# A change to a kernel

A Trainium2 kernel in raw Bass. Each change is traced through the code before it is run; then its result is given, and at the end why.

## The inputs

From the reference program:

~~~python
D_MODEL = 1024
BATCH = 1
SEQ = 512
DEPTH = 1
EPS = 1e-6
HG_HEADS = 8
HG_DK = 128
HG_DV = D_MODEL // HG_HEADS
HG_KW = HG_HEADS * HG_DK
HG_VW = HG_HEADS * HG_DV
HG_CHUNK = 32
CONV_WIDTH = D_MODEL
CONV_K = 31
IN_SIZES = (HG_KW, HG_KW, HG_VW, HG_VW, CONV_WIDTH, CONV_WIDTH, D_MODEL, D_MODEL)
IN_SPLITS = tuple(int(s) for s in np.cumsum(IN_SIZES)[:-1])
N_IN = sum(IN_SIZES)
PEER_HEADS = 8
PEER_NKEYS = 128
PEER_EXPERTS = PEER_NKEYS * PEER_NKEYS
PEER_DQ = 256
PEER_TOPK = 16
PEER_BLOCK = 128
DEPTH_2 = 2
N_MIXERS = 3
HEAD_DIM = 64
BLOCK = 128
D_FF = 4 * D_MODEL
A_HEADS = D_MODEL // HEAD_DIM
A_GROUPS = ((128, 1, 6), (512, 4, 5), (2048, 16, 5))
B_HEADS = D_MODEL // (2 * HEAD_DIM)
C_HEADS = D_MODEL // HEAD_DIM
C_KV_HEADS = 4
C_GROUP = C_HEADS // C_KV_HEADS
GRID_W = 64
ROPE_THETA = 10000.0
AXIS_ROPE_DIM = HEAD_DIM // 2
NUM_BUCKETS = 32
REL_MAX_DISTANCE = 1024
REL_BIAS_HEADS = A_HEADS
_drawn_inputs = setup_inputs
def setup_inputs(seed=0):
    out = dict(first_inputs(seed))
    for name, value in second_inputs(seed + 1).items():
        if name != "x":
            out[name + "_2"] = value
    return out
def setup_inputs(seed=0):
    import zlib
    import numpy as np
    out = dict(_drawn_inputs(seed))
    spreads = {}
    factors = {'ada_b': 2.876,
     'norm1_g': 6.731,
     'hg_norm_g': 8.0,
     'conv_b': 7.927,
     'conv_ln_g': 8.0,
     'conv_ln_b': 8.0,
     'norm2_g': 6.133,
     'norm_mix_g_2': 4.848,
     'norm_final_g_2': 8.237,
     'b_lambda_2': 4.903,
     'b_subln_g_2': 46.441,
     'norm_mlp_g_2': 3.424}
    for name, (base, spread) in spreads.items():
        noise = np.random.default_rng([zlib.crc32(name.encode()), seed]).standard_normal(out[name].shape)
        drawn = base * np.exp(spread * noise) if base else spread * noise
        out[name] = jnp.asarray(drawn.astype(out[name].dtype))
    for name, factor in factors.items():
        out[name] = (out[name] * factor).astype(out[name].dtype)
    return out
~~~

## The kernel

This version passes the check below. Parts that the changes do not touch are left out, as marked.

~~~python
from contextlib import ExitStack, contextmanager
import numpy as np
import concourse.bass as bass
from concourse import mybir
from concourse.alu_op_type import AluOpType as ALU
P = 128
T = 512
D = 1024
KT = D // P
TT = T // P
EPS = 1e-6
HEADS = 8
# ... lines 13 to 25 left out
BANKS = 4
Q_ADA1, Q_HEADS, Q_GATES, Q_WA, Q_WB, Q_WOUT, Q_WQ, Q_PEER = 0, 2, 6, 14, 15, 16, 17, 19
# ... lines 28 to 30 left out
N_SPLIT = 8 * (Q_END - Q_HEADS) - WHOLE
COLS = {}
# ... lines 33 to 39 left out
RS_NORM = (0, 10, 11, 12, 13, 14, 23, 24)
# ... lines 41 to 54 left out
    def done(self, ins):
        self.mark(ins)
        self.wait()
# ... lines 58 to 66 left out
def build(nc, panels, xT, cols, consts, lmask, keysT, oh, rel, blam, outT, gdram, adram, btab, strips_dram):
# ... lines 68 to 71 left out
    v_, s_, g_, t_ = nc.vector, nc.scalar, nc.gpsimd, nc.tensor
    ctx = ExitStack()
    with ctx:
# ... lines 75 to 83 left out
        ps = ctx.enter_context(nc.psum_tensor("ps", [P, 8, 512], F32))
# ... lines 85 to 89 left out
        sq, sq_r = both("sq", [P, KT, T])
# ... lines 91 to 94 left out
        ones = sb("ones", [P, P])
        act_out = sb("act_out", [P, 1, T])
        rbs = sb("rbs", [35, 16])
        ada = sb("ada", [P, 48])
# ... lines 99 to 139 left out
        soff = view(at + 10240, 2, 6, P)
# ... lines 141 to 169 left out
        vtok = view(8192, TT, D)
# ... lines 171 to 173 left out
        qs = sq[:, 3:5, :]
        ks = sq[:, 5:7, :]
# ... lines 176 to 194 left out
        act_step, dve_step, pool_step = sem("act_step"), sem("dve_step"), sem("pool_step")
        setup = sem("setup")
        sq_ready, u_ready = sem("sq_ready"), sem("u_ready")
# ... lines 198 to 200 left out
        tab_done, tab_sb, tab_dram = sem("tab_done"), sem("tab_sb"), sem("tab_dram")
        lb_sem = sem("lb_sem")
        f_ready, lf_ready, b_ready, ek_ready = sem("f_ready"), sem("lf_ready"), sem("b_ready"), sem("ek_ready")
        off_ready, off_done, soff_ready = sem("off_ready"), sem("off_done"), sem("soff_ready")
# ... lines 205 to 209 left out
        m_ready, lnsq_ready, upre = sem("m_ready"), sem("lnsq_ready"), sem("upre")
        shifted = sem("shifted")
# ... lines 212 to 235 left out
        @block.sync
        def _(sp):
            for j in range(RING):
                sp.dma_start(ring[:, j], panels[j]).then_inc(w_slot[j], 16)
            with sp.Fori(0, 8 * Q_END // RING - 1) as i:
                for j in range(RING):
                    sp.wait_ge(gemm_done, i * RING + (j + 1))
                    sp.dma_start(ring[:, j], panels[i * RING + (RING + j)]).then_inc(w_slot[j], 16)
            sp.wait_ge(u_ready, 72)
            sp.dma_start(outT, sq[:]).then_inc(out_done, 16)
            sp.wait_ge(out_done, 16)
        @block.tensor
        def _(pe):
            not_split = [8 * Q_HEADS]
            def start_panel(q8, j, split, unit=8):
                if unit == 4:
                    pe.wait_ge(lo_ready, q8 * 4 + (j + 1 - not_split[0]))
                    pe.wait_ge(bank_free[j], q8 * 1 + 0)
                    return
                if split:
                    pe.wait_ge(lo_ready, q8 * 8 + (j + 1 - not_split[0]))
                else:
                    pe.wait_ge(w_slot[j % RING], q8 * 32 + 16 * (j // RING + 1))
                if not (isinstance(q8, int) and q8 * 2 + j // BANKS == 0):
                    pe.wait_ge(bank_free[j % BANKS], q8 * 2 + j // BANKS)
            def panel(q8, j, x, n=T, unit=8):
                split = isinstance(x, tuple)
                start_panel(q8, j, split, unit)
                out = ps[:, j % BANKS, 0:n]
                for k in range(KT):
                    if split:
                        wh, wl = (w[:, j % RING, k, :] for w in (high_w, ring_r))
                        xh, xl = (part[:, k, :] for part in x)
                        t_.matmul(out, wh, xh, start=(k == 0), stop=False)
                        t_.matmul(out, wh, xl, start=False, stop=False)
                        last = t_.matmul(out, wl, xh, start=False, stop=(k == KT - 1))
                    else:
                        last = t_.matmul(out, ring[:, j % RING, k, :], x[:, k, 0:n], start=(k == 0), stop=(k == KT - 1))
                last.then_inc(gemm_done, 1)
            def panel_tok(q8, j, x):
                start_panel(q8, j, True)
                for tt in range(TT):
                    out = ps[:, j % BANKS, tt * P:(tt + 1) * P]
                    for k in range(KT):
                        wh, wl = (w[:, j % RING, k, :] for w in (high_w, ring_r))
                        xh, xl = (part[:, k, tt * P:(tt + 1) * P] for part in x)
                        t_.matmul(out, xh, wh, start=(k == 0), stop=False)
                        t_.matmul(out, xl, wh, start=False, stop=False)
                        last = t_.matmul(out, xh, wl, start=False, stop=(k == KT - 1))
                last.then_inc(gemm_done, 1)
            def stat(idx, tiles, ready, at):
                if idx:
                    pe.wait_ge(rs_ms, idx)
                for k, tile in enumerate(tiles):
                    pe.wait_ge(ready, at + k + 1)
                    last = t_.matmul(ps[:, 4, :], ones[:], tile, start=(k == 0), stop=(k == len(tiles) - 1))
                last.then_inc(stat_done, 1)
            def norm(r):
                stat(RS_NORM[r], [sq[:, k, :] for k in range(KT)], sq_ready, KT * r)
                pe.wait_ge(u_ready, KT * (r + (2 if r else 1)))
            pe.wait_ge(c_in, 16 * 6)
            for tab in range(2):
                for half in range(2):
# ... lines 299 to 310 stand in the diff
                pe.wait_ge(off_ready, h * 1 + 1)
                t_.matmul(ps[:, 5, 0:P], koff[:, 0, :], qoff[:, 0, :], start=True, stop=True)
                t_.matmul(ps[:, 5, P:2 * P], koff[:, 2, :], qoff[:, 3, :], start=True, stop=True).then_inc(off_done, 1)
                t_.matmul(ps[:, 6, 0:2 * P], koff[:, 3, :], qoff[:, 1:3, :], start=True, stop=True)
                t_.matmul(ps[:, 6, 2 * P:4 * P], koff[:, 1, :], qoff[:, 1:3, :], start=True, stop=True).then_inc(off_done, 1)
            def head_level(h, hh, n):
                bank = 7 if n % 2 == 0 else 5
                if n == 1:
                    pe.wait_ge(soff_ready, h * 2 + 1)
                elif n >= 2:
                    pe.wait_ge(lvl_evac, h * 8 + n)
                if n < 7:
                    pe.wait_ge(x_ready, h * 7 + (n + 1))
                for tt in range(TT):
                    if n < 7:
                        a = b = sq[:, n, tt * P:(tt + 1) * P]
                    else:
                        a, b = kb[:, hh, tt * P:(tt + 1) * P], qb[:, hh, tt * P:(tt + 1) * P]
                    last = t_.matmul(ps[:, bank, tt * P:(tt + 1) * P], a, b, start=True, stop=True)
                last.then_inc(lvl_done, 1)
            PAIRS = {(0, 1): 0, (2, 3): 1, (0, 2): 2, (0, 3): 3, (1, 2): 4, (1, 3): 5}
            def head_pv(h, hh):
                pe.wait_ge(soff_ready, h * 2 + 2)
                pe.wait_ge(lvl_evac, h * 8 + 9)
                for j in range(TT):
                    for i in range(j + 1):
                        S = sd[:, hh, j, :] if i == j else soff[:, hh, PAIRS[i, j], :]
                        last = t_.matmul(ps[:, 6, j * P:(j + 1) * P], vb[:, hh, i, :], S, start=(i == 0), stop=(i == j))
                last.then_inc(v_free, 1)
            def head_stat(h):
                pe.wait_ge(rs_ms, h * 1 + RS_HEAD)
                pe.wait_ge(osq_ready, h * 1 + 1)
                t_.matmul(ps[:, 4, :], ones[:], osq[:], start=True, stop=True).then_inc(stat_done, 1)
            def head_gemm(q8, j0, n):
                if n == 2:
                    panel_tok(q8, j0 + 2, (uT_r, ulo))
                else:
                    panel(q8, j0 + n, (uT_r, ulo))
            def head_step(h, hh, q8n, jn, nxt=True, before=True):
                if nxt:
                    head_gemm(q8n, jn, 0)
                    head_gemm(q8n, jn, 1)
                head_off(h)
                head_level(h, hh, 0)
                if before:
                    head_stat(h - 1 if isinstance(h, int) else h + (-1))
                head_level(h, hh, 1)
                if nxt:
                    head_gemm(q8n, jn, 2)
                for n in (2, 3, 4):
                    head_level(h, hh, n)
                if nxt:
                    head_gemm(q8n, jn, 3)
                for n in (5, 6, 7):
                    head_level(h, hh, n)
                head_pv(h, hh)
            for n in range(4):
                head_gemm(Q_HEADS, 0, n)
            head_step(0, 0, Q_HEADS, 4, before=False)
            with pe.Fori(0, HEADS // 2 - 1) as i:
                head_step(i * 2 + 1, 1, i + (Q_HEADS + 1), 0)
                head_step(i * 2 + 2, 0, i + (Q_HEADS + 1), 4)
            head_step(7, 1, None, None, nxt=False)
            head_stat(7)
            pe.wait_ge(u_ready, 2 * KT)
# ... lines 376 to 382 left out
            for k in range(KT):
                pe.wait_ge(cv_ready, k + 1)
                last = t_.matmul(ps[:, 5, :], ones[:], cv[:, k, :], start=(k == 0), stop=(k == KT - 1))
            last.then_inc(mean_done, 1)
            pe.wait_ge(in_ready, KT)
            for j in range(KT):
                if j == 4:
                    stat(RS_LN, [sq[:, k, :] for k in range(KT)], lnsq_ready, 0)
# ... lines 391 to 397 left out
            norm(1)
# ... lines 399 to 464 left out
            norm(2)
            def attention(s, r, q_qkv, q_wo):
                a = att[s]
                norm(r)
# ... lines 469 to 507 left out
                def bstat(u):
                    pe.wait_ge(rs_ms, u * 1 + RS_B)
                    pe.wait_ge(bsq_ready, u * 1 + 1)
                    t_.matmul(ps[:, 7, :], ones[:], sq[:, 0, :], start=True, stop=True).then_inc(stat_done, 1)
# ... lines 512 to 527 left out
                    values(7, 1, 0, 14, 0)
                    values(7, 1, 1, 15, 1)
                    pe.wait_ge(al_ready, 1)
                    for g in range(3):
                        for qt in range(TT):
                            last = t_.matmul(ps[:, g, qt * P:(qt + 1) * P], wg[:, g, qt:qt + 1].to_broadcast([P, P]), ident,
                                             start=True, stop=True)
                    last.then_inc(alb_done, 1)
                else:
                    logits(0, 0, 0)
                    logits(0, 0, 1)
                    with pe.Fori(0, 3) as i:
                        logits(i * 2 + 1, 1, 0)
                        logits(i * 2 + 1, 1, 1)
                        values(None, 0, 0, i * 2, 0)
                        bstat(i * 2)
                        logits(i * 2 + 2, 0, 0)
                        logits(i * 2 + 2, 0, 1)
                        values(None, 1, 0, i * 2 + 1, 0)
                        bstat(i * 2 + 1)
                    logits(7, 1, 0)
                    logits(7, 1, 1)
                    values(None, 0, 0, 6, 0)
                    bstat(6)
                    values(None, 1, 0, 7, 0)
                    bstat(7)
                pe.wait_ge(a["oT_ready"], 8)
                for j in range(8):
                    panel(q_wo, j, (uT_r, qT_r))
            attention(0, 3, Q_QKV_A, Q_WO_A)
            norm(4)
            hidden(1, Q_MLP_A, 4)
            attention(1, 5, Q_QKV_B, Q_WO_B)
            norm(6)
            hidden(2, Q_MLP_B, 4)
            norm(7)
        LAST = {1: Q_WOUT, 2: Q_PEER + 31, 4: Q_WO_A, 5: Q_MLP_A + 7, 6: Q_WO_B, 7: Q_MLP_B + 7}
        @block.scalar
        def _(act):
            S = Steps(act, act_step)
            for dst, src in ((cc[:], cols), (cst[:], consts), (ohs, oh), (rbs[:], rel), (lm, lmask),
                             (lam, blam)):
                act.dma_start(dst, src).then_inc(c_in, 16)
            act.dma_start(hT[:], xT).then_inc(x_in, 16)
            def taken(q8, j):
                act.wait_ge(gemm_done, q8 * 8 + (j + 1))
            def high(q8, j):
                if isinstance(q8, int) and 8 * q8 + j >= 8 * Q_END:
                    return
                act.wait_ge(w_slot[j % RING], q8 * 32 + 16 * (j // RING + 1))
                s_.activation(high_w[:, j % RING], ring[:, j % RING], ACT.Copy).then_inc(hi_ready, 1)
            def root(idx):
                act.wait_ge(rs_ms, idx + 1)
                s_.activation(sr[:], ms[:], ACT.Sqrt).then_inc(rs_sqrt, 1)
            def norm(r):
                if r:
                    act.wait_ge(stat_done, RS_NORM[r])
                else:
                    act.wait_ge(x_in, 16)
                for k in range(KT):
                    if r == 3:
                        act.wait_ge(u_ready, KT * 3 + k + 1)
                    elif r:
# ... lines 591 to 601 stand in the diff
            for n in range(4):
                s_.activation(gtab[:, n // 2, (n % 2) * 512:(n % 2) * 512 + 512], ps[0:16, 4 + n, :], ACT.Copy).then_inc(tab_sb, 1)
            act.wait_ge(tab_sb, 4)
# ... lines 605 to 616 stand in the diff
            def head_out(t):
                act.wait_ge(v_free, t * 1 + 3)
                act.wait_ge(og_ready, t * 1 + 2)
                s_.activation(ob[:], ps[:, 6, :], ACT.Copy).then_inc(o_copied, 1)
                act.wait_ge(o_copied, t * 1 + 2)
                s_.activation(osq[:], ob[:], ACT.Square).then_inc(osq_ready, 1)
            def head_root(t):
                act.wait_ge(rs_ms, t * 1 + (RS_HEAD + 1))
                s_.activation(sr[:], ms[:], ACT.Sqrt).then_inc(rs_sqrt, 1)
            def head(h, hh, q8, ahead, before=True):
                j0 = 4 * hh
                taken(q8, j0)
                act.wait_ge(f_ready, h * 1 + 1)
                act.wait_ge(og_ready, h * 1 + 1)
                s_.activation(eb[:], ps[:, 0, :], ACT.Exp, scale=-1.0).then_inc(bank_free[0], 1)
                taken(q8, j0 + 1)
                s_.activation(qb[:, hh, :], ps[:, 1, :], ACT.Copy).then_inc(bank_free[1], 1)
                taken(q8, j0 + 2)
                s_.activation(vb[:, hh], ps[:, 2, :].rearrange("p (a b) -> p a b", a=TT), ACT.Copy).then_inc(bank_free[2], 1)
                taken(q8, j0 + 3)
                s_.activation(gb[:, hh, :], ps[:, 3, :], ACT.Silu).then_inc(bank_free[3], 1)
                if ahead >= 1:
                    for j in (2, 3):
                        high(q8, j0 + 4 + j)
                act.wait_ge(f_ready, h * 1 + 2)
                s_.activation(lf[:], fb[:], ACT.Ln).then_inc(lf_ready, 1)
                act.wait_ge(b_ready, h * 1 + 1)
                s_.activation(eq[:, P:T], bb[:, P:T], ACT.Exp)
                for n in range(3):
                    s_.activation(ek[:, n * P:(n + 1) * P], bb[:, n * P:(n + 1) * P], ACT.Exp, scale=-1.0,
                                  bias=bb[:, n * P + P - 1:n * P + P])
                s_.activation(small[:, 40:42], bb[:, 2 * P - 1:3 * P:P], ACT.Exp).then_inc(ek_ready, 1)
# ... lines 649 to 655 stand in the diff
                if ahead >= 2:
# ... lines 657 to 666 stand in the diff
                head(i * 2 + 2, 0, i + (Q_HEADS + 1), 2)
            head(5, 1, Q_HEADS + 2, 2)
            head(6, 0, Q_HEADS + 3, 1)
            head(7, 1, Q_HEADS + 3, 0)
            head_out(7)
            head_root(7)
            with act.Fori(0, KT) as i:
                q8 = i + Q_GATES
                taken(q8, 0)
                act.wait_ge(bank_free[1], q8 * 2)
                s_.activation(sg[:, 0, :], ps[:, 0, :], ACT.Sigmoid).then_inc(bank_free[0], 1)
                n = 0
                for j in range(2, 8):
                    taken(q8, j)
                    if j in (3, 5):
                        dst = sga if j == 3 else sgb
                        s_.activation(dst[:, bass.ds(i, 1), :], ps[:, j % BANKS, :], ACT.Sigmoid).then_inc(bank_free[j % BANKS], 1)
                    else:
                        s_.activation(ada[:, bass.ds(i * 4 + (16 + n), 1)], ps[:, j % BANKS, 0:1], ACT.Identity,
                                      bias=cc[:, bass.ds(i * 4 + (COLS["ada_b"] + 16 + n), 1)]).then_inc(bank_free[j % BANKS], 1)
                        n += 1
            for j in range(3):
                high(Q_WA, j)
            act.wait_ge(stat_done, RS_LN)
            for k in range(KT):
                act.wait_ge(xc_ready, k + 1)
                s_.activation(sq[:, k, :], cv[:, k, :], ACT.Square).then_inc(lnsq_ready, 1)
                if k in (3, 5, 7):
                    taken(Q_WA, (k - 3) // 2)
                    high(Q_WA, (k - 3) // 2 + 3)
            for j in range(3, 6):
                if j == 4:
                    root(RS_LN)
                taken(Q_WA, j)
                high(Q_WA, j + 3)
            for j in range(6, 8):
                taken(Q_WA, j)
                high(Q_WA, j + 3)
            for k in range(KT):
                act.wait_ge(cvn_ready, k + 1)
                s_.activation(cv[:, k, :], cv[:, k, :], ACT.Silu, bias=col("ln_b", k)).then_inc(cvs_ready, 1)
            for q in (Q_WB, Q_WOUT):
                for j in range(KT):
                    taken(q, j)
                    high(q, j + 3)
            norm(1)
            for j in range(16):
                taken(Q_WQ, j)
                s_.activation(qpeer[:, j, :], ps[:, j % BANKS, :], ACT.Copy).then_inc(bank_free[j % BANKS], 1)
                high(Q_WQ, j + 3)
            act.dma_start(ky, keysT).then_inc(ky_in, 16)
            act.wait_ge(tab_dram, 16)
            act.dma_start(strips_dram, bass.AP(tensor=btab.tensor, offset=P - 1, ap=[[1024, 2 * A_HEADS], [-1, P], [1, STRIP]]))\
               .then_inc(strips_out, 16)
            for hp in range(16):
                act.wait_ge(sc_done, hp + 1)
                s_.activation(qpeer[:, hp, :], ps[:, hp % 4, :], ACT.Copy).then_inc(sc_sb, 1)
            def early(b4, j):
                act.wait_ge(gemm_done, b4 * 4 + (8 * Q_PEER + j + 1))
                act.wait_ge(a_out, b4 * 64 + (16 * j + 16))
                s_.activation(act_out[:, 0, :], ps[:, j, :], ACT.Gelu).then_inc(bank_free[j], 1)
                k = (j + 3) % RING
                act.wait_ge(w_slot[k], b4 * 16 + (16 * (2 * Q_PEER + (j + 3) // RING) + 16))
                s_.activation(high_w[:, k], ring[:, k], ACT.Copy).then_inc(hi_ready, 1)
# ... lines 731 to 733 left out
            with act.Fori(0, TT) as tt:
# ... lines 735 to 744 left out
                for c in range(4):
                    with act.Fori(0, 4) as i:
                        for par in range(2):
                            act.wait_ge(gmm_done, tt * 32 + i * 2 + (8 * c + par + 3))
                            s_.activation(gbuf[:, :, bass.ds(i * 8 + (32 * c + 4 * par), 4)].rearrange("p i t -> p t i"),
                                          ps[:, 6 + par, :].rearrange("p (a b) -> p a b", a=4), ACT.Copy).then_inc(g_evac, 1)
# ... lines 751 to 768 left out
            def up(s, q, g, par, first=False, fetch=True):
# ... lines 770 to 772 left out
                for j in range(8):
# ... lines 774 to 777 left out
                    high(q, j + 3)
            def down(q):
                for j in range(8):
                    taken(q, j)
                    high(q, j + 3)
# ... lines 783 to 793 left out
            def early_down(q, g, par, more=True):
                act.wait_ge(hid_ready[0], g * 8 + 8)
                gates(g + 2, par)
                for j in range(8):
                    fetch(g + (1 + (j + 4) // 8), (j + 4) % 8) if more or j < 4 else None
                    taken(q, j)
                    high(q, j + 3)
# ... lines 801 to 829 left out
            norm(2)
            def attention(s, r, q_qkv):
                a = att[s]
                norm(r)
                def token_major(j):
                    act.wait_ge(vt_done, 8 * s + j + 1)
                    s_.activation(vtok[:, :, j * P:(j + 1) * P], ps[:, 4 + j % 2, :].rearrange("p (a b) -> p a b", a=TT),
                                  ACT.Copy).then_inc(vt_sb, 1)
                for j in range(24):
                    taken(q_qkv, j)
                    if j < 8:
                        ins = s_.activation(qT[:, j, :], ps[:, j % BANKS, :], ACT.Copy, scale=0.125)
                    elif j < 16:
                        ins = s_.activation(kT[:, j - 8, :], ps[:, j % BANKS, :], ACT.Copy)
                    else:
                        if j >= 18:
                            act.wait_ge(vt_done, 8 * s + j - 17)
                        ins = s_.activation(vf[:, j % 2, :], ps[:, j % BANKS, :], ACT.Copy)
                    ins.then_inc(bank_free[j % BANKS], 1)
                    high(q_qkv, j + 3)
# ... lines 850 to 857 left out
                def exps(n, par, hh, more=True):
                    for qt in range(TT):
                        act.wait_ge(a["nm_ready"], n * 8 + (4 * hh + qt + 1))
                        s_.activation(pb[:, par, hh, qt, :], pb[:, par, hh, qt, :], ACT.Exp, bias=nm[:, hh, qt:qt + 1],
# ... lines 862 to 864 left out
                def values(n, par, hh, u):
                    for qt in range(TT):
                        act.wait_ge(a["tr_done"], u * 4 + (qt + 1))
                        s_.activation(pt[:, hh if s == 0 else par, :, qt * P:(qt + 1) * P],
                                      ps[:, 4 + qt % 2, :].rearrange("p (a b) -> p a b", a=TT), ACT.Copy).then_inc(a["pt_ready"], 1)
                    act.wait_ge(a["av_done"], u * 1 + 1)
                    if s == 0:
                        rows = slice(64 * hh, 64 * hh + 64)
                        s_.activation(qT[rows, bass.ds(n, 1), :] if not isinstance(n, int) else qT[rows, n:n + 1, :],
                                      ps[rows, 6 + hh, :], ACT.Copy).then_inc(a["o_ready"], 1)
                    else:
                        s_.activation(sq[:, 1 + par, :], ps[:, 6, :], ACT.Copy).then_inc(a["o_ready"], 1)
                        act.wait_ge(a["o_ready"], u * 1 + 2)
                        act.wait_ge(stat_done, u * 1 + RS_B)
                        s_.activation(sq[:, 0, :], sq[:, 1 + par, :], ACT.Square).then_inc(bsq_ready, 1)
                        act.wait_ge(rs_ms, u * 1 + (RS_B + 1))
                        s_.activation(sr[:], ms[:], ACT.Sqrt).then_inc(rs_sqrt, 1)
                def stage(n, par):
                    sl = slice(n, n + 1) if isinstance(n, int) else bass.ds(n, 1)
                    s_.activation(qs[:, par:par + 1, :], qT[:, sl, :], ACT.Copy).then_inc(a["staged"], 1)
                    s_.activation(ks[:, par:par + 1, :], kT[:, sl, :], ACT.Copy).then_inc(a["staged"], 1)
                    vsl = slice(n * P, n * P + P) if isinstance(n, int) else bass.ds(n * P, P)
                    s_.activation(vs[:, par], vtok[:, :, vsl], ACT.Copy).then_inc(a["staged"], 1)
# ... lines 888 to 894 left out
                if s == 0:
# ... lines 896 to 911 left out
                    exps(7, 1, 1, more=False)
                    values(7, 1, 0, 14)
                    values(7, 1, 1, 15)
                    act.wait_ge(a["lse"], 1)
                    s_.activation(zs[:, 2], zs[:, 1], ACT.Ln).then_inc(a["lse"], 1)
                    act.wait_ge(a["lse"], 3)
                    s_.activation(zs[:, 1], zs[:, 0], ACT.Exp).then_inc(a["lse"], 1)
                    act.wait_ge(alb_done, 1)
                    for g in range(3):
                        s_.activation(alb[:, g, :], ps[:, g, :], ACT.Copy).then_inc(alb_sb, 1)
                else:
                    exps(0, 0, 0)
                    exps(0, 0, 1)
                    with act.Fori(0, 3) as i:
                        exps(i * 2 + 1, 1, 0)
                        exps(i * 2 + 1, 1, 1)
                        values(None, 0, 0, i * 2)
                        stage(i * 2 + 2, 0)
                        exps(i * 2 + 2, 0, 0)
                        exps(i * 2 + 2, 0, 1)
                        values(None, 1, 0, i * 2 + 1)
                        stage(i * 2 + 3, 1)
                    exps(7, 1, 0, more=False)
                    exps(7, 1, 1, more=False)
                    values(None, 0, 0, 6)
                    values(None, 1, 0, 7)
            attention(0, 3, Q_QKV_A)
            for j in range(8):
                taken(Q_WO_A, j)
                high(Q_WO_A, j + 3)
            norm(4)
            hidden(1, Q_MLP_A, 4)
            act.wait_ge(lb_sem, 3)
            s_.activation(lamc[:, 0:2], lamc[:, 0:2], ACT.Exp).then_inc(lb_sem, 1)
            attention(1, 5, Q_QKV_B)
            for j in range(8):
                taken(Q_WO_B, j)
                high(Q_WO_B, j + 3)
            norm(6)
            hidden(2, Q_MLP_B, 4)
            norm(7)
        @block.vector
        def _(ve):
            S = Steps(ve, dve_step)
            def taken(q8, j):
                ve.wait_ge(gemm_done, q8 * 8 + (j + 1))
            def evacuated(q8, j):
                ve.wait_ge(bank_free[j % BANKS], q8 * 2 + (j // BANKS + 1))
            def carry_waits():
                ve.sem_inc(carried, 1)
            def newton(idx):
                ve.wait_ge(rs_sqrt, idx * 1 + 1)
                S.done(v_.reciprocal(rt[:], sr[:]))
                S.done(v_.tensor_tensor(rstd[:], rt[:], rt[:], ALU.mult))
                S.done(v_.tensor_tensor(rstd[:], rstd[:], ms[:], ALU.mult))
                S.done(v_.tensor_scalar(rstd[:], rstd[:], -0.5, 1.5, ALU.mult, ALU.add))
                S.done(v_.tensor_tensor(rstd[:], rstd[:], rt[:], ALU.mult))
            def rsqrt(idx, width, bank=4):
                ve.wait_ge(stat_done, idx * 1 + 1)
                v_.tensor_scalar(ms[:], ps[:, bank, :], 1.0 / width, EPS, ALU.mult, ALU.add).then_inc(rs_ms, 1)
                newton(idx)
            def split_to(high, low, src):
# ... lines 974 to 980 stand in the diff
                    if r < 2:
                        ins.then_inc(upre, 1)
                    elif r in (2, 7):
                        ins.then_inc(u_ready, 1)
                    else:
                        S.done(ins)
                        split_to(uT_r[:, k, :], sq_r[:, k, :], sq[:, k, :]).then_inc(u_ready, 1)
                if r < 2:
# ... lines 989 to 995 stand in the diff
            l1 = cc[:, COLS["lb1"]:COLS["lb1"] + 8]
            S.done(v_.tensor_tensor(lbt[:, 16:24], l0, l1, ALU.max))
            S.done(v_.tensor_tensor(lbt[:, 0:8], l0, lbt[:, 16:24], ALU.subtract))
            v_.tensor_tensor(lbt[:, 8:16], l1, lbt[:, 16:24], ALU.subtract).then_inc(lb_sem, 1)
            ve.wait_ge(lb_sem, 2)
            S.done(v_.tensor_tensor(lbt[:, 16:24], lbt[:, 0:8], lbt[:, 8:16], ALU.add))
            S.done(v_.reciprocal(lbt[:, 16:24], lbt[:, 16:24]))
            S.done(v_.tensor_tensor(small[:, 8:16], lbt[:, 0:8], lbt[:, 16:24], ALU.mult))
            S.done(v_.tensor_scalar(small[:, 16:24], small[:, 8:16], -1.0, 1.0, ALU.mult, ALU.add))
            for n in range(2):
                S.done(v_.tensor_tensor_reduce(out=lamt[:], in0=lam[:, 2 * n, :], in1=lam[:, 2 * n + 1, :], scale=1.0, scalar=0.0,
                                               op0=ALU.mult, op1=ALU.add, accum_out=lamc[:, n:n + 1]))
            v_.tensor_scalar(subc[:], col("subln"), 1.0 - LAMBDA_INIT, None, ALU.mult).then_inc(lb_sem, 1)
            def gain_of(r):
# ... lines 1010 to 1015 stand in the diff
            ve.wait_ge(tab_dram, 16)
            norm(0, lambda k: small[:, 24 + k:25 + k])
            def seg(x, L):
                y = x.rearrange("p (s w) -> p s w", w=2 * L)
                n = T // (2 * L)
                return y[:, :, 0:L], y[:, :, L:2 * L], y[:, :, L - 1:L].broadcast_to([P, n, L])
            def head_mean(t):
                ve.wait_ge(stat_done, t * 1 + (RS_HEAD + 1))
                v_.tensor_scalar(ms[:], ps[:, 4, :], 1.0 / P, EPS, ALU.mult, ALU.add).then_inc(rs_ms, 1)
            def head_gate(t, hh):
                newton(t + RS_HEAD)
                ve.wait_ge(o_copied, t * 1 + 2)
                S.done(v_.scalar_tensor_tensor(out=osc, in0=ob[:], scalar=cc[:, t + COLS["hgn"]:t + COLS["hgn"] + 1] if isinstance(t, int)
                                               else cc[:, bass.ds(t * 1 + COLS["hgn"], 1)], in1=rstd[:],
                                               op0=ALU.mult, op1=ALU.mult))
                to = og[:, t:t + 1, :] if isinstance(t, int) else og[:, bass.ds(t, 1), :]
                v_.tensor_tensor(to, osc.unsqueeze(1), gb[:, hh, :].unsqueeze(1), ALU.mult).then_inc(og_ready, 1)
            def head(h, hh, q8, before=True):
                j0 = 4 * hh
                evacuated(q8, j0)
                S.done(v_.tensor_scalar(eb[:], eb[:], 1.0, None, ALU.add))
                S.done(v_.reciprocal(fb[:], eb[:]))
                v_.tensor_scalar(fb[:], fb[:], small[:, bass.ds(h * 1 + 16, 1)], small[:, bass.ds(h * 1 + 8, 1)],
                                 ALU.mult, ALU.add).then_inc(f_ready, 1)
                ve.wait_ge(f_ready, h * 1 + 2)
                S.done(v_.tensor_scalar(kb[:, hh, :], fb[:], -1.0, 1.0, ALU.mult, ALU.add))
                ve.wait_ge(lf_ready, h * 1 + 1)
                for n in range(TT):
                    ins = v_.tensor_tensor_scan(out=bb[:, n * P:(n + 1) * P], data0=ones[:], data1=lf[:, n * P:(n + 1) * P],
                                                initial=0.0, op0=ALU.mult, op1=ALU.add)
                ins.then_inc(b_ready, 1)
                ve.wait_ge(b_ready, h * 1 + 1)
                def differences(n):
                    l, r, m = seg(bb, LEVELS[n])
                    dl, dr, _ = seg(db[:, n % 2, :], LEVELS[n])
                    v_.tensor_tensor(dl, m, l, ALU.subtract)
                    v_.tensor_tensor(dr, r, m, ALU.subtract).then_inc(d_ready, 1)
                differences(0)
                ve.wait_ge(ek_ready, h * 1 + 1)
                evacuated(q8, j0 + 1)
                q, k = qb[:, hh, :], kb[:, hh, :]
                S.mark(v_.tensor_tensor(qoff[:, 0:2, :], q[:, P:3 * P].rearrange("p (a b) -> p a b", a=2), eq[:, P:3 * P].rearrange("p (a b) -> p a b", a=2), ALU.mult))
                S.mark(v_.tensor_tensor(qoff[:, 3, :], q[:, 3 * P:], eq[:, 3 * P:], ALU.mult))
                S.done(v_.tensor_tensor(koff[:, 0:3, :], k[:, 0:3 * P].rearrange("p (a b) -> p a b", a=3), ek[:, 0:3 * P].rearrange("p (a b) -> p a b", a=3), ALU.mult))
                v_.tensor_scalar(qoff[:, 2, :], qoff[:, 3, :], small[:, 41:42], None, ALU.mult)
                v_.tensor_scalar(koff[:, 3, :], koff[:, 0, :], small[:, 40:41], None, ALU.mult).then_inc(off_ready, 1)
# ... lines 1062 to 1068 stand in the diff
                            ve.wait_ge(x_ready, h * 7 + n)
                        differences(n + 1)
                    ve.wait_ge(e_ready, h * 7 + (n + 1))
                    dl, dr, _ = seg(db[:, n % 2, :], LEVELS[n])
                    ql, qr, _ = seg(q, LEVELS[n])
                    kl, kr, _ = seg(k, LEVELS[n])
                    xl, xr, _ = seg(sq[:, n, :], LEVELS[n])
                    v_.tensor_tensor(xl, dl, kl, ALU.mult)
                    v_.tensor_tensor(xr, dr, qr, ALU.mult).then_inc(x_ready, 1)
                ve.wait_ge(v_free, h * 1 + 1)
                for n in range(8):
                    ve.wait_ge(lvl_done, h * 8 + (n + 1))
                    if n:
                        ve.wait_ge(lvl_evac, h * 8 + (n + 1))
                    bank = 7 if n % 2 == 0 else 5
                    carry_waits()
                    v_.copy_predicated(sd[:, hh], lm[:, n, :].unsqueeze(1).broadcast_to([P, TT, P]),
                                       ps[:, bank, :].rearrange("p (a b) -> p a b", a=TT)).then_inc(lvl_evac, 1)
            head(0, 0, Q_HEADS, before=False)
            with S.loop(HEADS // 2 - 2, 24) as i:
                head(i * 2 + 1, 1, i + Q_HEADS)
                head(i * 2 + 2, 0, i + (Q_HEADS + 1))
            head(5, 1, Q_HEADS + 2)
            head(6, 0, Q_HEADS + 3)
            taken(Q_HEADS + 3, 7)
            for k in range(KT):
                v_.tensor_tensor(uT[:, k, :], uT_r[:, k, :], ulo[:, k, :], ALU.add).then_inc(u_ready, 1)
            head(7, 1, Q_HEADS + 3)
            head_mean(7)
            head_gate(7, 1)
            PAD = CONV_K - 1
            S.done(v_.memset(glu[:, 0:PAD], 0.0))
            with S.loop(KT, CONV_K - 1) as i:
                q8 = i + Q_GATES
                taken(q8, 1)
                evacuated(q8, 0)
                v_.tensor_tensor(glu[:, PAD:PAD + T], ps[:, 1, :], sg[:, 0, :], ALU.mult).then_inc(bank_free[1], 1)
                ve.wait_ge(bank_free[1], q8 * 2 + 1)
                c = cv[:, bass.ds(i, 1), :]
                def tap(n):
                    return cc[:, bass.ds(i * CONV_K + (COLS["conv_w"] + n), 1)]
                S.done(v_.tensor_scalar(c, glu[:, 0:T].unsqueeze(1), tap(0), cc[:, bass.ds(i * 1 + COLS["conv_b"], 1)], ALU.mult, ALU.add))
                for n in range(1, CONV_K):
                    ins = v_.scalar_tensor_tensor(out=c, in0=glu[:, n:n + T].unsqueeze(1), scalar=tap(n), in1=c, op0=ALU.mult, op1=ALU.add)
                    if n < CONV_K - 1:
                        S.done(ins)
                    else:
                        ins.then_inc(cv_ready, 1)
                        ve.wait_ge(cv_ready, i * 1 + 1)
            taken(Q_GATES + 7, 7)
            for k in range(KT):
                split_to(uT_r[:, k, :], og_r[:, k, :], og[:, k, :]).then_inc(in_ready, 1)
            ve.wait_ge(mean_done, 1)
            S.done(v_.tensor_scalar(mu[:], ps[:, 5, :], 1.0 / D, None, ALU.mult))
            for k in range(KT):
                v_.tensor_tensor(cv[:, k, :], cv[:, k, :], mu[:], ALU.subtract).then_inc(xc_ready, 1)
            for j in range(4):
                taken(Q_WA, j)
                v_.tensor_tensor(sga[:, j, :], sga[:, j, :], ps[:, j % BANKS, :], ALU.mult).then_inc(bank_free[j % BANKS], 1)
            rsqrt(RS_LN, D)
            for k in range(KT):
                v_.scalar_tensor_tensor(out=cv[:, k, :], in0=cv[:, k, :], scalar=col("ln_g", k), in1=rstd[:],
# ... lines 1131 to 1144 left out
            def residual(q8, j, gain=None):
                taken(q8, j)
                if gain is not None:
                    ins = v_.scalar_tensor_tensor(out=hT[:, j, :], in0=ps[:, j % BANKS, :], scalar=ada[:, gain + j:gain + j + 1],
# ... lines 1149 to 1155 left out
            norm(1, lambda k: small[:, 32 + k:33 + k])
# ... lines 1157 to 1255 left out
            norm(2, lambda k: col("final", k))
            def attention(s, r):
                a = att[s]
                norm(r, lambda k: col("mix0" if s == 0 else "mix1", k))
# ... lines 1260 to 1290 left out
                def out_b(u, par):
                    rsqrt(u + RS_B, P, 7)
                    S.done(v_.scalar_tensor_tensor(out=rt[:], in0=sq[:, 1 + par, :], scalar=subc[:, 0:1], in1=rstd[:],
# ... lines 1294 to 1351 left out
            norm(4, lambda k: col("mlp0", k))
# ... lines 1353 to 1359 left out
            norm(6, lambda k: col("mlp1", k))
            hidden(2, Q_MLP_B, 4)
            norm(7, lambda k: col("final2", k))
# ... lines 1363 to 1374 left out
def lay_out(inputs):
    f = {k: np.asarray(v) for k, v in inputs.items()}
    def pan(w):
        K, N = w.shape
        return w.reshape(K // D, KT, P, N // P, P).transpose(0, 3, 2, 1, 4)
# ... lines 1380 to 1387 left out
    ada = pan(f["ada_w"][0])[0]
    z = pan(f["w_in"][0])[0].reshape(8, 8, P, KT, P)
    zq, zf, zi, zg, zca, zcb, zga, zgb = z
    seq = [ada[0:16]]
    seq.append(np.stack([zf, zq, zi, zg], 1).reshape(32, P, KT, P))
    rest = ada[16:48].reshape(8, 4, P, KT, P)
# ... lines 1394 to 1415 left out
    s_, t_ = np.arange(P)[:, None], np.arange(P)[None, :]
# ... lines 1417 to 1438 left out
def kernel(**inputs):
# ... lines 1440 to 1455 left out
    return np.ascontiguousarray(np.asarray(y).transpose(2, 1, 0).reshape(1, T, D))
~~~

## The check

Each version is built for the chip and then run in the instruction-level simulator with its race detector on. The run must end, and the outputs must be finite and agree with the reference within bounds. A version can fail by a data race, a semaphore race, a deadlock, NaN or inf, wrong values, a read of memory that it has not written, or a refusal by the build. The simulator fills memory that was never written with NaN and refuses most reads of bytes that still belong to an earlier tile.

## Change 1, to the kernel above

~~~diff
--- before.py
+++ after.py
@@ -299,12 +299,15 @@
                     last = t_.matmul(ps[0:16, 4 + 2 * tab + half, :], rbs[:], ohs[:, tab, half * 512:half * 512 + 512],
                                      start=True, stop=True)
             last.then_inc(tab_done, 1)
+            pe.wait_ge(tab_sb, 1)
+            pe.wait_ge(setup, 1)
+            stat(0, [sq[:, k, :] for k in range(KT)], sq_ready, 0)
             pe.wait_ge(silu_c, 1)
             cvec = small[:, 0:8].unsqueeze(2)
             for j in range(16):
                 panel(j // 8, j % 8, cvec, 1)
             pe.wait_ge(tab_sb, 4)
-            norm(0)
+            pe.wait_ge(u_ready, KT)
             def head_off(h):
                 pe.wait_ge(lvl_evac, h * 8 + 1)
                 pe.wait_ge(o_copied, h * 1 + 1)
@@ -591,11 +594,13 @@
                         act.wait_ge(bank_free[k % BANKS], 2 * LAST[r] + k // BANKS + 1)
                     s_.activation(sq[:, k, :], hT[:, k, :], ACT.Square).then_inc(sq_ready, 1)
                 root(RS_NORM[r])
-                if r < 2:
-                    for k in range(KT):
-                        act.wait_ge(upre, KT * r + k + 1)
-                        s_.activation(sq[:, k, :], sq[:, k, :], ACT.Identity,
-                                      bias=ada[:, 24 * r + k:24 * r + k + 1]).then_inc(shifted, 1)
+                if r == 1:
+                    shift(r)
+            def shift(r):
+                for k in range(KT):
+                    act.wait_ge(upre, KT * r + k + 1)
+                    s_.activation(sq[:, k, :], sq[:, k, :], ACT.Identity,
+                                  bias=ada[:, 24 * r + k:24 * r + k + 1]).then_inc(shifted, 1)
             act.wait_ge(c_in, 16 * 6)
             s_.activation(small[:, 0:8], cc[:, COLS["c"]:COLS["c"] + 8], ACT.Silu).then_inc(silu_c, 1)
             act.wait_ge(tab_done, 1)
@@ -605,12 +610,14 @@
             act.dma_start(btab.rearrange("s h x -> h s x"), gtab).then_inc(tab_dram, 16)
             act.wait_ge(lb_sem, 1)
             s_.activation(lbt[:, 0:16], lbt[:, 0:16], ACT.Exp).then_inc(lb_sem, 1)
+            norm(0)
             for n in range(16):
                 taken(n // 8, n % 8)
                 s_.activation(ada[:, n:n + 1], ps[:, n % BANKS, 0:1], ACT.Identity, bias=col("ada_b", n)).then_inc(bank_free[n % BANKS], 1)
-            norm(0)
-            for j in range(4):
-                high(Q_HEADS, j)
+                if n >= 13:
+                    high(Q_HEADS, n - 13)
+            shift(0)
+            high(Q_HEADS, 3)
             for j in range(2):
                 taken(Q_HEADS, j)
                 high(Q_HEADS, 4 + j)
@@ -649,7 +656,13 @@
                 for n in range(7):
                     if n == 1 and before:
                         head_out(h + (-1))
-                    if n == 3 and before:
+                    if n == 2:
+                        act.wait_ge(off_done, h * 2 + 1)
+                        s_.activation(soff[:, hh, 0:2, :], ps[:, 5, 0:2 * P].rearrange("p (a b) -> p a b", a=2), ACT.Copy).then_inc(soff_ready, 1)
+                    if n == 3:
+                        act.wait_ge(off_done, h * 2 + 2)
+                        s_.activation(soff[:, hh, 2:6, :], ps[:, 6, :].rearrange("p (a b) -> p a b", a=4), ACT.Copy).then_inc(soff_ready, 1)
+                    if n == 4 and before:
                         head_root(h + (-1))
                     act.wait_ge(d_ready, h * 7 + (n + 1))
                     s_.activation(db[:, n % 2, :], db[:, n % 2, :], ACT.Exp).then_inc(e_ready, 1)
@@ -657,10 +670,6 @@
                     for j in (0, 1):
                         taken(q8, j0 + 4 + j)
                         high(q8, j0 + 8 + j)
-                act.wait_ge(off_done, h * 2 + 1)
-                s_.activation(soff[:, hh, 0:2, :], ps[:, 5, 0:2 * P].rearrange("p (a b) -> p a b", a=2), ACT.Copy).then_inc(soff_ready, 1)
-                act.wait_ge(off_done, h * 2 + 2)
-                s_.activation(soff[:, hh, 2:6, :], ps[:, 6, :].rearrange("p (a b) -> p a b", a=4), ACT.Copy).then_inc(soff_ready, 1)
             head(0, 0, Q_HEADS, 3, before=False)
             with act.Fori(0, HEADS // 2 - 2) as i:
                 head(i * 2 + 1, 1, i + Q_HEADS, 2)
@@ -974,7 +983,8 @@
                 S.done(v_.tensor_scalar(high, src, 1.0, None, ALU.mult))
                 return v_.tensor_tensor(low, src, high, ALU.subtract)
             def norm(r, gain):
-                rsqrt(RS_NORM[r], D)
+                if r:
+                    rsqrt(RS_NORM[r], D)
                 for k in range(KT):
                     ins = v_.scalar_tensor_tensor(out=(hT if r == 2 else sq)[:, k, :], in0=hT[:, k, :], scalar=gain(k),
                                                   in1=rstd[:], op0=ALU.mult, op1=ALU.mult)
@@ -989,7 +999,8 @@
                     for k in range(KT):
                         ve.wait_ge(shifted, KT * r + k + 1)
                         split_to(uT_r[:, k, :], (sq_r if r else ulo)[:, k, :], sq[:, k, :]).then_inc(u_ready, 1)
-            S.done(v_.memset(ones[:], 1.0))
+            v_.memset(ones[:], 1.0).then_inc(setup, 1)
+            ve.wait_ge(setup, 1)
             S.done(v_.memset(sd[:], 0.0))
             ve.wait_ge(c_in, 16 * 6)
             l0 = cc[:, COLS["lb0"]:COLS["lb0"] + 8]
@@ -1010,6 +1021,7 @@
                 name = "norm1" if r == 0 else "norm2"
                 S.done(v_.tensor_scalar(small[:, 48:56], ada[:, 24 * r + 8:24 * r + 16], 1.0, None, ALU.add))
                 S.done(v_.tensor_tensor(small[:, 24 + 8 * r:32 + 8 * r], small[:, 48:56], cc[:, COLS[name]:COLS[name] + 8], ALU.mult))
+            rsqrt(0, D)
             for j in range(4):
                 evacuated(1, 4 + j)
             gain_of(0)
@@ -1062,7 +1074,7 @@
                 for n in range(7):
                     if n == 2 and before:
                         head_mean(h + (-1))
-                    if n == 4 and before:
+                    if n == 5 and before:
                         head_gate(h + (-1), 1 - hh)
                     if n < 6:
                         if n:
~~~

### Trace

**Step 1. Hunks in order.**
- PE preamble: new waits on `tab_sb`≥1 and `setup`≥1, then `stat(0, …)` into bank 4 ahead of the 16 ada panels; `norm(0)` becomes `pe.wait_ge(u_ready, KT)`.
- ACT `norm`: the shift loop is factored into `shift(r)`, called inside only for r == 1.
- ACT preamble: `norm(0)` goes before the ada evacuations; `high(Q_HEADS, 0..2)` go into the loop at n = 13..15; `shift(0)` and `high(Q_HEADS, 3)` follow.
- ACT `head`: soff copies move from after the level loop to n == 2 (bank 5) and n == 3 (bank 6); `head_root` moves from n == 3 to n == 4.
- DVE `norm`: no `rsqrt` for r == 0. The `ones` memset increments `setup`, and DVE waits on it.
- DVE: `rsqrt(0, D)` is placed before the `evacuated(1, 4 + j)` waits.
- DVE `head`: `head_gate` moves from n == 4 to n == 5.

**Step 2. Can the early stat write bank 4 while it is in use?** The table matmuls write `ps[0:16, 4 + 2 * tab + half, :]`, banks 4 to 7. ACT copies bank 4 + n for n = 0..3, each incrementing `tab_sb`. The Trainium skill's PSUM page calls ScalarE's queue strict FIFO, so `tab_sb`≥1 means the n = 0 copy of bank 4 has completed. PE then writes bank 4 while ACT may still read 5, 6 and 7, which are different banks. The old `tab_sb`≥4 still stands before any head matmul reaches banks 5 to 7.

**Step 3. Operands of that stat.** `ones` is written by `v_.memset(ones[:], 1.0).then_inc(setup, 1)`, and PE waits on `setup`≥1. Is `setup` incremented anywhere else? The printed code shows only its declaration; the Pool block and other lines are left out, so nothing more can be claimed. Even without it, ACT waits on `lb_sem`≥1 (incremented by DVE after that memset and its wait) before its squares. The `sq` tiles are covered by `pe.wait_ge(ready, at + k + 1)`, values 1..8.

**Step 4. Is there a cycle in the preamble?** PE: `c_in`, tables, `tab_sb`≥1, `setup`, then `sq_ready` 1..8. ACT: silu, `tab_done`, four copies, table DMA, `lb_sem`≥1, Exp (value 2), x_in, eight squares, `root(0)` on `rs_ms`≥1. DVE: `setup`, `lb_sem`≥2, the lambda work (value 3), then `rsqrt(0)` on `stat_done`≥1. PE reaches `stat_done` with only squares needed; DVE writes `ms` and increments `rs_ms`; ACT takes the root; DVE runs newton. ACT is not draining banks 0 to 3 while in `root(0)`, so PE may stop at the fifth ada panel, but it has already given the stat. No edge leads back.

**Step 5. Ada loop and the highs.** `start_panel` puts q8·32 on `w_slot`, that is two 16s per eight panels, so RING is 4. At n = 13, `high(2, 0)` waits on `w_slot[0]` ≥ 80, the fifth load, panel 16. SP issues it after `gemm_done`≥13 (i = 3, j = 0), and ACT has already seen 14. At n = 14 panel 17 needs 14; at n = 15 panel 18 needs 15; panel 19 needs 16. PE panel 14 needs `bank_free[2]` from n = 10, already given. The hi order stays 0, 1, 2, 3, 4, 5, so a consumer counting `hi_ready` keeps its mapping. The consumer itself is left out.

**Step 6. Does the shift still close?** DVE waits on `bank_free[0..3]` ≥ 4, given at n = 12..15, with no DVE work needed by the highs between. It then runs `gain_of(0)`, `tab_dram`, and `norm(0)` giving `upre` 1..8. `shift(0)` waits for k+1. Its bias `ada[:, k]` was written by ACT; the path through `bank_free`, DVE and `upre` orders that write. `rstd` was closed by `S.done`. DVE overwriting `sq` comes after `stat_done`, hence after PE's reads and ACT's squares. `hT` is ordered by `x_in` → `sq_ready` → `stat_done`.

**Step 7. Work now before `tab_dram`.** Could `gtab`, still read by the DMA, share bytes with something written earlier than before? ACT's squares into `sq` had no `tab_dram` order previously either: ACT's only gates were `gemm_done` and `w_slot`, so that pair's order is not changed. What is newly early is `ms`, `sr`, `rt` and `rstd`. Their allocations are left out; they are indexed `ms[:]`, like the `sb(...)` tensors `ones[:]` and `rbs[:]`, whereas `gtab` goes to its DMA bare. Nothing printed shows an overlap.

**Step 8. PE and ACT in a head, h = 0.** `before=False`. ACT n = 0 and 1 use `d_ready` 1 and 2; DVE gives `off_ready` before its level loop, so `head_off(0)` needs nothing from ACT's later levels. At n = 2 ACT waits on `off_done`≥1, copies bank 5, `soff_ready` 1; at n = 3 `off_done`≥2, copies bank 6, `soff_ready` 2. PE level 0 writes bank 7 meanwhile; level 1 writes bank 5 only after `soff_ready`≥1, and `head_pv` writes bank 6 after ≥2. No bank is shared.

**Step 9. Middle head, h = 3.** PE first runs gemms 0 and 1 of head 4; their highs were issued at the end of ACT head 2 and their banks freed at the top of head 3. `head_off(3)` waits on `lvl_evac`≥25 (DVE's end of head 2) and `o_copied`≥4, given by `head_out(2)` at ACT n = 1. Had the copy stood at n = 0 or 1 ahead of `head_out`, it would be circular; it stands at n = 2. ACT waits on `off_done`≥7, then `d_ready` 24 (differences(2), issued at DVE n = 1, before `head_mean`). DVE n = 2 `head_mean(2)` needs `head_stat(2)`, which follows `head_off` and level 0 (`x_ready`≥22, from DVE n = 0) and needs osq from n = 1. ACT n = 3 wants `off_done`≥8 and differences(3), issued after that mean. ACT n = 4 `head_root(2)` needs the `rs_ms` from DVE n = 2. DVE n = 5 `head_gate` then needs the sqrt from ACT n = 4. Everything precedes its use.

**Step 10. Last head, h = 7.** No next gemm; `off_done` 15 and 16 are met by `head_off(7)`, after `o_copied`≥8 from `head_out(6)`. `head_out(7)` and `head_root(7)` stay outside.

**Step 11. Reuse of soff and gate buffers.** `soff[:, hh]` in head h was last read by `head_pv(h-2)`; `head_out(h-1)` at n = 1 waited on a later `v_free`, so the n = 2 write follows. `ob` and `osq` are rewritten only in the next head's `head_out`, which waits on `og_ready`. Could `osc`, whose definition is left out, lie in soff? Nothing printed says so. `sr` is rewritten after `rs_ms`, which DVE issues after its previous newton.

**Step 12. Step counts.** `S.loop(…, 24)`: per head three dones, three marked products, newton 5 and osc 1 make 12; two heads make 24. Moving the gate keeps the count. The dropped `S.done` on `ones` lies outside any loop.

**Step 13. Weighing.** No printed line gives a fault. The riskiest new access is ACT's read of banks 5 and 6 in mid-loop, closed by `act.wait_ge(off_done, …)` together with PE's `soff_ready` waits. What remains open is unseen uses of `setup` and unseen view overlaps. The forecast is a pass.

Verdict before the run: it passes the check (chance of passing: 84 in 100).

### Result

The version passed the check.

## Why change 1 passed

A near version failed with a data race:

~~~text
RaceCondition: Single-core race (core 0)
READ(ones) without proper synchronization with prior op WRITE(ones) which is DVE instruction #1, but this READ is only synchronized with DVE instructions through #0.
Prior Instruction I-16051 : DVE Memset out=[dt.float32@ones_set:[[128, 128], [1, 128]]] mode=Const constant=1065353216  update:S[dve_step]++1
Current Instruction I-115 :  PE Matmult wait:S[sq_ready]>=1 out=[dt.float32@ps_set+2048:[[4096, 128], [1, 512]]] in=[dt.float32@sq_set:[[4096, 128], [1, 512]], dt.float32@ones_set:[[128, 128], [1, 128]]] start_tensor_calc=True stop_tensor_calc=False tile_size=(128, 128) tile_position=(0, 0) 
~~~

From that version to this one:

~~~diff
--- before.py
+++ after.py
@@ -301,4 +301,5 @@
             last.then_inc(tab_done, 1)
             pe.wait_ge(tab_sb, 1)
+            pe.wait_ge(setup, 1)
             stat(0, [sq[:, k, :] for k in range(KT)], sq_ready, 0)
             pe.wait_ge(silu_c, 1)
@@ -606,9 +607,9 @@
             for n in range(4):
                 s_.activation(gtab[:, n // 2, (n % 2) * 512:(n % 2) * 512 + 512], ps[0:16, 4 + n, :], ACT.Copy).then_inc(tab_sb, 1)
-            norm(0)
             act.wait_ge(tab_sb, 4)
             act.dma_start(btab.rearrange("s h x -> h s x"), gtab).then_inc(tab_dram, 16)
             act.wait_ge(lb_sem, 1)
             s_.activation(lbt[:, 0:16], lbt[:, 0:16], ACT.Exp).then_inc(lb_sem, 1)
+            norm(0)
             for n in range(16):
                 taken(n // 8, n % 8)
@@ -999,5 +1000,6 @@
                         ve.wait_ge(shifted, KT * r + k + 1)
                         split_to(uT_r[:, k, :], (sq_r if r else ulo)[:, k, :], sq[:, k, :]).then_inc(u_ready, 1)
-            S.done(v_.memset(ones[:], 1.0))
+            v_.memset(ones[:], 1.0).then_inc(setup, 1)
+            ve.wait_ge(setup, 1)
             S.done(v_.memset(sd[:], 0.0))
             ve.wait_ge(c_in, 16 * 6)
~~~

The easiest place to break is the moved `stat(0, ...)`. Its matmuls read `ones`, and PE now reaches them before the ada panels.

In the near version ACT ran `norm(0)` before `act.wait_ge(lb_sem, 1)`, so its squares, and the `sq_ready` increments PE waits on, followed nothing from DVE past the memset. `tab_sb` also comes from ACT. The memset itself only updated `dve_step`, on which the printed PE code does not wait. The message names that pair: the DVE Memset of `ones` with `update:S[dve_step]++1`, and the PE Matmult with `wait:S[sq_ready]>=1`, ordered only through DVE #0.

Two lines close it now. `v_.memset(ones[:], 1.0).then_inc(setup, 1)` with `pe.wait_ge(setup, 1)` orders the pair directly, provided that no left-out line also increments `setup`. `norm(0)` after the `lb_sem` wait also orders it: DVE increments `lb_sem` after the memset has completed, then ACT increments `sq_ready`, then PE reads. The kernel before the change had no such `setup` pair: ACT's `lb_sem` wait ordered the read there, through `sq_ready` and also through the `bank_free` waits of the ada panels. With the stat moved, no run with only one of the two closures is shown.

The rule, from the message and the code: each read of what another engine wrote needs a chain of waits back to its producer.

On a chip. No chip run of this version is shown, and a pass in the simulator leaves that open.

The trace in hindsight. Step 3 decided it: it names the `setup` wait and, separately, the `lb_sem` path through `sq_ready`. Two statements in step 7 are false. The first is "ACT's only gates were gemm_done and w_slot". In the old order, between the table DMA and the squares ACT waited on `lb_sem`, on `gemm_done` through `taken`, and on `x_in`; its own `w_slot` waits came after `norm(0)`. The conclusion survives, since none of these is `tab_dram`. The second is the list "What is newly early is ms, sr, rt and rstd", which leaves out `high_w`: `high(Q_HEADS, 0..2)` used to follow the shift loop, whose `upre` DVE gives after its `tab_dram` wait, and now stand before `shift(0)`.

The recounted values 80, 13, 25, 24, 22 and 8 hold. Steps 3, 7 and 11 left open unseen uses of `setup` and view overlaps; the pass shows only that none of them made a fault in the simulator.

To carry over. When a read is moved ahead of work that used to precede it, trace each operand, constants included, back to its writer through the waits that remain. Where an engine other than that of another operand's producer wrote the operand, a wait on that producer covers it only if the producer's engine had itself waited on the writer, directly or through a chain of waits.
